# Two-layer trunk with token mixers and routed 32-expert feed-forward

A Trainium2 kernel in raw Bass, and a series of changes to it. Each change is traced through the code, then its result is given.

The kernel runs one instruction block per engine, ordered by counting semaphores, over two layers that each hold a mixer (`even`, `odd`) and a mixture of `NE` = 32 experts. The sync engine streams `w_gate`, `w_up` and `w_down` into a ring of nine slots; experts run three to a turn, nine turns in a loop, and experts 27 to 31 unrolled. For each expert the PE forms gate and up products in `GU` with the 512 hidden columns cut into four pieces on four 32-partition groups, the Scalar engine applies Silu, and the Vector engine multiplies into `hh` and transposes it in 32x32 blocks into `hhT`. The PE's `down` contracts `hhT` with `w_down` into `YB`, the Scalar engine copies that to `yy`, and `scatter` adds it to the residual held in PSUM banks 0 to 3. A `further` loop repeats this for experts that hold more than `CAP` = 32 tokens.

## The inputs

The reference program's inputs, by name, type and shape:

~~~text
x: float32 [1, 256, 1024]
even_w_in: float32 [1, 1024, 2560]
even_w_out: float32 [1, 1024, 1024]
gmlp_w_s: float32 [1, 8, 128, 128]
gmlp_b_s: float32 [1, 8, 128]
gmlp_v_gain: float32 [1, 8, 64]
odd_w_in: float32 [1, 1024, 3072]
odd_conv_w: float32 [1, 3, 1024]
odd_w_out: float32 [1, 1024, 1024]
norm_mix: float32 [2, 1024]
norm_ffn: float32 [2, 1024]
router_group: float32 [2, 1024, 4]
router_expert: float32 [2, 4, 1024, 8]
w_gate: float32 [2, 32, 1024, 512]
w_up: float32 [2, 32, 1024, 512]
w_down: float32 [2, 32, 512, 1024]
norm_final: float32 [1024]
~~~

## The kernel

This version passes the check below. Parts that the changes do not touch are left out, as marked.

~~~python
from contextlib import ExitStack, contextmanager
import concourse.bass as bass
from concourse import mybir
F32 = mybir.dt.float32
F32R = mybir.dt.float32r
I32 = mybir.dt.int32
ALU = mybir.AluOpType
ACT = mybir.ActivationFunctionType
AX_X = mybir.AxisListType.X
P = 128
D = 1024
S = 256
TT = S // P
K = D // P
HK = K // 2
HD = 64
NH = 8
G = 4
EG = 8
NE = G * EG
FF = 512
CAP = 32
NP = P // CAP
FP = FF // NP
DP = D // NP
CONV = 3
EPS = 1e-6
BIG = 1e30
LINEAR = 40.0
RING = 9
LAG = 2
SLOT = 4096
TRI = 3
TRIS = -(-NE // TRI)
TURNS = TRIS - 2
CHUNKS = 2
KC = K // CHUNKS
MAX_MORE = (S - 1) // CAP
MAX_TOTAL = 2 * S // CAP
L_EVEN = 0
EARLY = TURNS * TRI
PER_MOE = 3 * NE - 2
L_MOE = [7, 7 + PER_MOE + 8]
L_ODD = 7 + PER_MOE
L_GAIN = L_MOE[1] + PER_MOE
def trunk(nc, x_in, even_w_in, even_w_out, gmlp_w_s, gmlp_b_s, gmlp_v_gain, odd_w_in, odd_conv_w,
          odd_w_out, norm_mix, norm_ffn, router_group, router_expert, w_gate, w_up, w_down,
          norm_final, out):
    with ExitStack() as ctx:
        def sb(name, cols, dt=F32, rows=P):
            return ctx.enter_context(nc.sbuf_tensor(name, [rows, cols], dt))
        def sem(name):
            return ctx.enter_context(nc.semaphore(name))
        def sb_halves(name, cols, pieces=1):
            with ExitStack() as first:
                halves = [first.enter_context(nc.sbuf_tensor(f"{name}_halves{i}", [P, cols // pieces], F32R))
# ... lines 57 to 84 left out
        PAD = CONV - 1
# ... lines 86 to 102 left out
        TAIL = 6
# ... lines 104 to 115 left out
        HALO = NE // 2
# ... lines 117 to 138 left out
        psum = ctx.enter_context(nc.psum_tensor("psum", [P, 8, 512], F32))
        bank = [psum[:, i, :] for i in range(8)]
        GU, YB, BA, BB = bank[4], bank[5], bank[6], bank[7]
# ... lines 142 to 172 left out
        o_ready = sem("o_ready")
        pc_ready, pc_taken = sem("pc_ready"), sem("pc_taken")
        ph_ready, y_made = sem("ph_ready"), sem("y_made")
        pb_ready = sem("pb_ready")
        logits_ready, tops_ready, exps_ready = sem("logits_ready"), sem("tops_ready"), sem("exps_ready")
        chosen_ready, rank_ready, extra_ready = sem("chosen_ready"), sem("rank_ready"), sem("extra_ready")
        sel_ready, gathered, xg_ready = sem("sel_ready"), sem("gathered"), sem("xg_ready")
        wsel_ready, cmb_turned, cmb_ready = sem("wsel_ready"), sem("cmb_turned"), sem("cmb_ready")
        gu_ready, silu_ready, h_ready = sem("gu_ready"), sem("silu_ready"), sem("h_ready")
        hhT_ready, y_ready, yy_ready = sem("hhT_ready"), sem("y_ready"), sem("yy_ready")
        xs = [{n: sem(f"x{n}{l}") for n in (
            "landed", "gate", "sel", "gathered", "xg", "gu", "silu", "h", "hhT", "turned", "evac", "y", "yy", "done")}
            for l in range(2)]
        block = ctx.enter_context(nc.Block())
        def slot(n):
            return ring[:, (n % RING) * SLOT:(n % RING + 1) * SLOT]
        def wide(n):
            return slot(n).rearrange("p (k f) -> p k f", k=K)
        def tall(n):
            return slot(n).rearrange("p (j d) -> p j d", j=4)
        def lo_slot(n):
            return slot_halves[n % RING][:, :]
        def hi_slot(n):
            return lo_slot(n - LAG)
# ... lines 197 to 209 left out
        def is_split(n):
            return L_EVEN <= n < L_MOE[0] or L_ODD <= n < L_MOE[1]
        def split_number(n):
            return n - L_EVEN if n < L_MOE[0] else L_MOE[0] - L_EVEN + n - L_ODD
        def wait_landed(eng, n, turns=0):
            eng.wait_ge(landed[n % RING], (turns + (n // RING + (n % RING > 0))) * 16)
        @contextmanager
        def further(eng):
            total = eng.value_load(extra[0:1, 2 * NE:2 * NE + 1], min_val=0, max_val=MAX_TOTAL)
            @contextmanager
            def each():
                with eng.Fori(0, NE) as e:
                    blocks = eng.value_load(extra[0:1, bass.ds(e, 1)], min_val=0, max_val=MAX_MORE)
                    before = eng.value_load(extra[0:1, bass.ds(e + NE, 1)], min_val=0, max_val=MAX_TOTAL)
                    with eng.If(blocks > 0):
                        with eng.Fori(0, blocks) as r:
                            yield e, r, before + r + 1
                    eng.nop()
            each.total = total
            with eng.If(total > 0):
                yield each
            eng.nop()
        def after(l, e):
            return e + (NE * l + 1)
        def rest_entry(l, e):
            return L_MOE[l] + 3 * e - 2
        def after_z(l, e):
            return e + ((NE + 1) * l + 2)
        def after_chunk(l, T, q):
            return T * CHUNKS + (CHUNKS * TRIS * l + q + 1)
        @block.sync
        def _(sp):
            def load(n, src, dst):
                sp.dma_start(dst, src).then_inc(landed[n % RING], 16)
            def fill(n, src, dst):
                former = n - RING
                if is_split(former + LAG):
                    former += LAG
                if former >= 0:
                    sp.wait_ge(*used_up(former))
                load(n, src, dst)
            def cols(w, c):
                return w[:, c * 512:(c + 1) * 512].rearrange("(p k) f -> p k f", k=K)
            def outrows(w, r):
                return w[r * 512:(r + 1) * 512, :].rearrange("(j p) d -> p j d", p=P)
            def load_early(l, i):
                w = (w_gate, w_up)[i][l, EARLY].rearrange("(p k) f -> p k f", k=K)
                for half in range(2):
                    sp.dma_start(early[i][half].rearrange("p (k f) -> p k f", k=HK),
                                 w[:, HK * half:HK * (half + 1), :]).then_inc(early_landed[i], 16)
            def expert(l, b, i):
                e = b * TRI + i
                for mat, (w, used) in enumerate(((w_gate, gate_used), (w_up, gu_ready), (w_down, y_ready))):
                    n = L_MOE[l] + 3 * i + mat
                    src = w[l, e].rearrange("(p j) d -> p j d", p=P) if mat == 2 else \
                        w[l, e].rearrange("(p k) f -> p k f", k=K)
                    dst = tall(n) if mat == 2 else wide(n)
                    if isinstance(b, int):
                        if (l, i, mat) == (0, TRI - 1, 1):
                            sp.wait_ge(even_lo, 6)
                            load_early(l, 0)
                        fill(n, src, dst)
                    else:
                        sp.wait_ge(used, after(l, e - TRI) if mat == 0 else after(l, e - TRI))
                        load(n, src, dst)
            def experts(l):
# ... lines 276 to 281 left out
                load_early(l, 1)
                with sp.Fori(1, TURNS) as b:
                    for i in range(TRI):
                        expert(l, b, i)
                for e in range(EARLY, NE):
                    n = rest_entry(l, e)
                    if e != EARLY:
                        fill(n, w_gate[l, e].rearrange("(p k) f -> p k f", k=K), wide(n))
                        fill(n + 1, w_up[l, e].rearrange("(p k) f -> p k f", k=K), wide(n + 1))
                    fill(n + 2, w_down[l, e].rearrange("(p j) d -> p j d", p=P), tall(n + 2))
                X = xs[l]
                sp.wait_ge(extra_ready, l + 1)
                with further(sp) as each:
                    with each() as (e, r, n):
                        for mat, w in enumerate((w_gate, w_up, w_down)):
                            sp.wait_ge(X[("done", "gate", "gu")[mat]], n)
                            if mat < 2:
                                src = w[l, e].rearrange("(p k) f -> p k f", k=K)
                                dst = xb.rearrange("p (k f) -> p k f", k=K)
                            else:
                                src = w[l, e].rearrange("(p j) d -> p j d", p=P)
                                dst = xb.rearrange("p (j d) -> p j d", j=4)
                            sp.dma_start(dst, src).then_inc(X["landed"], 16)
            def small_loads():
                sp.dma_start(rows[0:24, :], odd_conv_w[0].rearrange("c (j p) -> (c j) p", p=P)).then_inc(smalls_loaded[2], 16)
                sp.dma_start(rows[24:28, :], gmlp_v_gain[0].rearrange("(j a) d -> j (a d)", a=2)).then_inc(smalls_loaded[3], 16)
                for l in range(2):
                    sp.dma_start(rgraw[:, l], router_group[l].rearrange("(p k) g -> p k g", k=K)).then_inc(smalls_loaded[5], 16)
                    sp.dma_start(reraw[:, l], router_expert[l].rearrange("g (p k) e -> p g k e", k=K)).then_inc(smalls_loaded[6], 16)
            for t in range(TT):
                sp.dma_start(x[:, t, :], x_in[0, t * P:(t + 1) * P, :]).then_inc(x_loaded[t], 16)
            sp.dma_start(gains[:, 0:4:2, :], norm_mix.rearrange("n (p k) -> p n k", k=K)).then_inc(smalls_loaded[0], 16)
            sp.dma_start(gains[:, 1:4:2, :], norm_ffn.rearrange("n (p k) -> p n k", k=K)).then_inc(smalls_loaded[1], 16)
            for n, c in enumerate((2, 3, 4, 1, 0)):
                if n == 0:
                    for half in range(2):
                        ks = slice(HK * half, HK * (half + 1))
                        sp.dma_start(wide(L_EVEN)[:, ks, :], cols(even_w_in[0], c)[:, ks, :]).then_inc(first_landed[half], 16)
                    small_loads()
                else:
# ... lines 322 to 336 left out
        def _(pool):
            steps = [0]
            def link(ins):
                steps[0] += 1
                ins.then_inc(pool_step, 1)
                pool.wait_ge(pool_step, steps[0])
            def ramp(t, base, step, chan, op, fill):
                link(pool.affine_select(out=t[:, :], in_=t[:, :], compare_op=op, fill=fill, base=base,
                                        pattern=[[step, P]], channel_multiplier=chan))
# ... lines 346 to 364 left out
            for i in (5, 6):
                pool.wait_ge(smalls_loaded[i], 32)
            for l in range(2):
                pool.tensor_copy(rw[:, l, :, 0:G], rgraw[:, l])
# ... lines 369 to 372 left out
        def _(act):
# ... lines 374 to 402 left out
            def norm(n):
                if n == 2:
                    weight_hi(L_ODD, 0)
                roots(n)
                if n == 2:
                    weight_hi(L_ODD, 1)
                act.wait_ge(rstd_ready, TT * (n + 1))
                act.activation(hn[:, 1, HK:].rearrange("p k q -> p q k"),
                               x[:, 1, :].rearrange("p (q k) -> p q k", k=K)[:, :, HK:],
                               ACT.Copy, scale=rstd[:, 1:2]).then_inc(hn_act, 1)
                if n == 0:
                    act.wait_ge(smalls_loaded[0], 16)
                    act.wait_ge(smalls_loaded[1], 16)
                    weight_hi(L_EVEN, 0)
                if n % 2 == 0:
                    for j in range(4):
                        act.wait_ge(turned, 4 * n + j + 1)
                        for kk in range(2):
                            k = 2 * j + kk
                            last = act.activation(hT_hi[:, k, :], bank[4 + j][:, kk * S:(kk + 1) * S], ACT.Copy,
                                                  scale=gains[:, n, k:k + 1])
                        last.then_inc(hi_made, 1)
                    if n == 0:
                        weight_hi(L_EVEN, 1)
                    return
                for j in (1, 3):
                    act.wait_ge(turned, 4 * n + j + 1)
                    for kk in range(2):
                        k = 2 * j + kk
                        last = act.activation(hT[:, k, :], bank[4 + j][:, kk * S:(kk + 1) * S], ACT.Copy,
                                              scale=gains[:, n, k:k + 1])
                    last.then_inc(hT_act, 1)
                preload(ACT.Exp)
            def even():
                L = L_EVEN
                def hi(i):
                    for half in range(2):
                        weight_hi(L + i, half)
                hi(1)
                for j in range(2):
                    act.wait_ge(q_ready, j + 1)
                    act.activation(qT[:, 2 * j:2 * j + 2, :], bank[j][:, :].rearrange("p (j t) -> p j t", j=2),
                                   ACT.Copy, scale=HD ** -0.5).then_inc(q_taken, 1)
                hi(2)
                hi(3)
                def logs(h0):
                    for h in range(h0, h0 + 4):
                        act.wait_ge(clip_ready, h + 1)
                        ins = act.activation(att[h % 4], att[h % 4], ACT.Exp)
                        if h < h0 + 3:
                            link(ins)
                    link(ins)
                    for h in range(h0, h0 + 4):
                        act.activation(att[h % 4], att[h % 4], ACT.Ln, bias=1.0).then_inc(ln_ready, 1)
                def weights(h0):
                    for h in range(h0, h0 + 4):
                        blk = att[h % 4].rearrange("p (b t) -> p b t", b=3)
                        act.wait_ge(low_ready, h + 1)
                        act.activation(blk[:, 0:3:2, :], blk[:, 0:3:2, :], ACT.Exp)
                        act.activation(att[h % 4][:, P:2 * P], bank[h % 4][:, P:2 * P], ACT.Exp).then_inc(a_ready, 1)
                logs(0)
                hi(4)
                weights(0)
                for t in range(TT):
                    act.wait_ge(v_ready, t + 1)
                    act.activation(v[:, t, :], bank[6 + t][:, :], ACT.Gelu).then_inc(v_gelu, 1)
                hi(5)
                act.wait_ge(ssv_ready, 1)
                act.activation(ssv[:, :], ssv[:, :], ACT.Sqrt, bias=eps[:, 0:1], scale=1.0 / HD).then_inc(stdv_ready, 1)
                act.wait_ge(z_ready, NH)
                act.dma_start(ws, gmlp_w_s[0].rearrange("g t s -> t g s")).then_inc(ws_loaded, 16)
                for a in range(2):
                    src = gmlp_b_s[0].rearrange("(j a) t -> a j t", a=2)[a]
                    act.dma_start(bs[64 * a:64 * a + 64], src.partition_broadcast(HD)).then_inc(bs_loaded, 16)
                logs(4)
                for j in range(2):
                    act.wait_ge(u_ready, j + 1)
                    act.activation(uT[:, 2 * j:2 * j + 2, :], bank[4 + j][:, :].rearrange("p (j t) -> p j t", j=2),
                                   ACT.Gelu).then_inc(u_gelu, 1)
                weights(4)
                for j in range(4):
                    act.wait_ge(gate_made, j + 1)
                    act.activation(mix_hi[0][:, j, :], uT[:, j, :], ACT.Copy).then_inc(even_hi, 1)
                act.wait_ge(av_taken, 1)
                act.activation(mix_hi[0][:, 4:6, :], att_out, ACT.Copy).then_inc(even_hi, 1)
                act.wait_ge(av_ready, 2)
                act.activation(mix_hi[0][:, 6:8, :], bank[4][:, :].rearrange("p (j t) -> p j t", j=2),
                               ACT.Copy).then_inc(even_hi, 1)
                hi(6)
            def odd():
                L = L_ODD
# ... lines 494 to 496 left out
                def c_copy(s):
                    if s:
                        act.wait_ge(y_made, 2)
                    for j in range(2):
                        act.wait_ge(pc_ready, 2 * s + j + 1)
                        act.activation(cbuf[:, 2 * j:2 * j + 2, :], bank[j][:, :].rearrange("p (j t) -> p j t", j=2),
                                       ACT.Copy).then_inc(pc_taken, 1)
                def mixer_hi(s):
                    for j in range(2):
                        act.wait_ge(mix_made, 2 * s + j + 1)
                        act.activation(mix_hi[1][:, 4 * s + 2 * j:4 * s + 2 * j + 2, :], cv[:, 2 * j:2 * j + 2, :],
                                       ACT.Copy).then_inc(mix_hi_made, 1)
                hi(1)
                c_copy(0)
# ... lines 511 to 515 left out
                hi(5)
                hi(6)
                mixer_hi(1)
                hi(7)
            def expert(l, e):
                act.wait_ge(gu_ready, after(l, e))
                act.activation(sg, GU[:, 0:FP], ACT.Silu).then_inc(silu_ready, 1)
                act.wait_ge(cmb_turned, after(l, e))
                act.activation(cmb, BB[:, 0:S], ACT.Copy).then_inc(cmb_ready, 1)
                act.wait_ge(y_ready, after(l, e))
                act.activation(yy, YB[:, 0:DP], ACT.Copy).then_inc(yy_ready, 1)
            def moe(l):
                act.wait_ge(tops_ready, l + 1)
                for t in range(TT):
                    act.activation(gs[:, t, :], lg[:, t, 0:G], ACT.Exp, bias=gneg[:, t:t + 1], accum_out=gsum[:, t:t + 1])
                    last = act.activation(ex[:, t, :], ml[:, t, 0:NE], ACT.Exp, bias=eneg[:, t:t + 1])
                last.then_inc(exps_ready, 1)
                preload(ACT.Silu)
                with act.Fori(0, TURNS) as b:
                    for i in range(TRI):
                        expert(l, b * TRI + i)
                for e in range(TURNS * TRI, NE):
                    expert(l, e)
                X = xs[l]
                act.wait_ge(extra_ready, l + 1)
                with further(act) as each:
                    with each() as (e, r, n):
                        act.wait_ge(X["gu"], n)
                        act.activation(sg, GU[:, 0:FP], ACT.Silu).then_inc(X["silu"], 1)
                        act.wait_ge(X["turned"], n)
                        act.activation(cmb, BB[:, 0:S], ACT.Copy).then_inc(X["evac"], 1)
                        act.wait_ge(X["y"], n)
                        act.activation(yy, YB[:, 0:DP], ACT.Copy).then_inc(X["yy"], 1)
                    act.wait_ge(X["done"], each.total + 1)
                    preload(ACT.Sqrt)
            norm(0)
            even()
            norm(1)
            moe(0)
            norm(2)
# ... lines 556 to 566 left out
        def _(dve):
# ... lines 568 to 572 left out
            def update(n, t):
                dve.wait_ge(o_ready, (TT + 1) * ((n - 1) // 2) + (t + 1 if n % 2 else TT + 1))
                src = psum[:, 2 * t:2 * t + 2, :] if n % 2 else psum[:, 0:NP, DP * t:DP * (t + 1)]
                xt = x[:, t, :].rearrange("p (c d) -> p c d", c=2 if n % 2 else NP)
                if n % 2:
                    dve.tensor_tensor(xt, src, xt, ALU.add).then_inc(x_ready, 1)
                else:
                    dve.tensor_copy(xt, src).then_inc(x_ready, 1)
            def weight_lo(n, half):
                c = slice(SLOT // 2 * half, SLOT // 2 * (half + 1))
                dve.wait_ge(w_hi, 2 * split_number(n) + half + 1)
                dve.tensor_tensor(lo_slot(n)[:, c], slot(n)[:, c], hi_slot(n)[:, c].bitcast(F32),
                                  ALU.subtract).then_inc(w_lo, 1)
            def norm(n):
                if n == 2:
                    for t in range(TT):
                        update(n, t)
                for t in range(TT):
                    if n % 2:
                        update(n, t)
                    dve.wait_ge(std_ready, TT * n + t + 1)
                    dve.reciprocal(rstd[:, t:t + 1], ssq[:, t:t + 1]).then_inc(rstd_ready, 1)
                    dve.wait_ge(rstd_ready, TT * n + t + 1)
                    ks = slice(0, K) if t == 0 else slice(0, HK)
                    dve.tensor_scalar(hn[:, t, ks].rearrange("p k q -> p q k"),
                                      x[:, t, :].rearrange("p (q k) -> p q k", k=K)[:, :, ks],
                                      rstd[:, t:t + 1], None, ALU.mult).then_inc(hn_dve, 1)
                if n % 2 == 0:
                    weight_lo(L_EVEN if n == 0 else L_ODD, 0)
                if n == 0:
                    dve.wait_ge(smalls_loaded[0], 16)
                    dve.wait_ge(smalls_loaded[1], 16)
                    dve.wait_ge(turned, 4)
                if n % 2 == 0:
                    for j in range(4):
                        dve.wait_ge(hi_made, 2 * n + j + 1)
                        for kk in range(2):
                            k = 2 * j + kk
                            last = dve.scalar_tensor_tensor(out=hT_lo[n // 2][:, k, :], in0=bank[4 + j][:, kk * S:(kk + 1) * S],
                                                            scalar=gains[:, n, k:k + 1], in1=hT_hi[:, k, :].bitcast(F32),
                                                            op0=ALU.mult, op1=ALU.subtract)
                        last.then_inc(lo_made, 1)
                    weight_lo(L_EVEN if n == 0 else L_ODD, 1)
                    return
                for j in (0, 2):
                    dve.wait_ge(turned, 4 * n + j + 1)
                    dve.tensor_tensor(hT[:, 2 * j:2 * j + 2, :], bank[4 + j][:, :].rearrange("p (k t) -> p k t", k=2),
                                      gains[:, n, 2 * j:2 * j + 2].unsqueeze(2).to_broadcast([P, 2, S]),
                                      ALU.mult).then_inc(hT_dve, 1)
            def even():
                L = L_EVEN
                def lo(i):
                    for half in range(2):
# ... lines 626 to 638 left out
                def softplus(h0):
                    for h in range(h0, h0 + 4):
# ... lines 641 to 643 left out
                        dve.tensor_tensor(blk, blk, below[:, :].unsqueeze(1).to_broadcast([P, 2, P]),
                                          ALU.mult).then_inc(sp_ready, 1)
                def lows(h0):
                    for h in range(h0, h0 + 4):
# ... lines 648 to 659 left out
                for t in range(TT):
                    dve.wait_ge(v_gelu, t + 1)
                    link(dve.tensor_tensor(vsq, v[:, t, :], v[:, t, :], ALU.mult))
                    ins = dve.tensor_reduce(ssv[:, NH * t:NH * (t + 1)], vsq.rearrange("p (g c) -> p g c", g=NH),
                                            AX_X, ALU.add)
                    ins.then_inc(ssv_ready, 1) if t == TT - 1 else link(ins)
                dve.wait_ge(stdv_ready, 1)
                link(dve.reciprocal(rsv[:, :], ssv[:, :]))
                for t in range(TT):
                    vg = v[:, t, :].rearrange("p (g c) -> p g c", g=NH)
                    dve.tensor_tensor(vg, vg, rsv[:, NH * t:NH * (t + 1)].unsqueeze(2).to_broadcast([P, NH, HD]),
                                      ALU.mult).then_inc(vn_ready, 1)
                dve.wait_ge(av_ready, 1)
                dve.wait_ge(router_ready, 1)
# ... lines 674 to 678 left out
                for j in range(2):
                    dve.tensor_tensor(ws[:, 4 * j:4 * j + 4, :], bank[6 + j][:, :].rearrange("p (g t) -> p g t", g=4),
                                      upto[:, :].unsqueeze(1).to_broadcast([P, 4, P]), ALU.mult).then_inc(ws_ready, 1)
                lows(4)
                dve.wait_ge(bs_loaded, 32)
                dve.wait_ge(u_gelu, 2)
                dve.wait_ge(cols_ready, 1)
                def gated_lo(j):
                    dve.wait_ge(even_hi, j + 1)
                    dve.tensor_tensor(mix_lo[0][:, j, :], uT[:, j, :], mix_hi[0][:, j, :].bitcast(F32),
                                      ALU.subtract).then_inc(even_lo, 1)
                for j in range(4):
                    if j % 2 == 0:
# ... lines 692 to 694 left out
                    link(dve.scalar_tensor_tensor(out=mixed.rearrange("p (c t) -> p c t", c=2), in0=g3,
                                                  scalar=colsT[:, 24 + j:25 + j],
                                                  in1=bs[:, j, :].unsqueeze(1).to_broadcast([P, 2, P]),
                                                  op0=ALU.mult, op1=ALU.add))
                    dve.tensor_tensor(uT[:, j, :], mixed, uT[:, j, :], ALU.mult).then_inc(gate_made, 1)
                    if j:
                        gated_lo(j - 1)
# ... lines 702 to 709 left out
            def odd():
                L = L_ODD
# ... lines 712 to 766 left out
            def route(l):
# ... lines 768 to 793 left out
                dve.tensor_scalar(eneg, top8[:, :, 0:1].rearrange("p t o -> p (t o)"), -1.0, None,
                                  ALU.mult).then_inc(tops_ready, 1)
                pos3 = pos[:, :].rearrange("p (t e) -> p t e", t=TT)[:, :, 0:NE]
                dve.wait_ge(rank_ready, l + 1)
# ... lines 798 to 820 left out
                    link(dve.tensor_tensor(dst[:, HALO:], src[:, HALO:], src[:, HALO - step:HALO - step + NE], ALU.add))
                    step, n = 2 * step, n + 1
                total = sums[n % 2]
                link(dve.tensor_copy(extra[:, 0:NE], more))
                link(dve.tensor_tensor(extra[:, NE:2 * NE], total[:, HALO:], more, ALU.subtract))
                link(dve.tensor_copy(extra[:, 2 * NE:], total[:, HALO + NE - 1:]))
                dve.sem_inc(extra_ready, 1)
            def at(e, t):
                return (e + t * (NE + 1))
            def turn_h():
                return dve.transpose(hhT.rearrange("p (j c) -> p j c", j=NP), hh.rearrange("p (q j) -> p j q", j=NP))
            def select(l, T):
                for i in range(TRI):
                    for t in range(TT):
                        c = at(T * TRI + i, t)
                        last = dve.tensor_scalar(sel[:, t, CAP * i:CAP * (i + 1)], count[:, 0:CAP],
                                                 pos[:, bass.ds(c, 1)], None, ALU.is_equal)
                last.then_inc(sel_ready, 1)
            def weigh(l, e):
                for t in range(TT):
# ... lines 841 to 845 left out
            def gather(l, T):
                for q in range(CHUNKS):
                    dve.wait_ge(gathered, after_chunk(l, T, q))
                    b = (BA, BB)[q % 2]
                    dve.tensor_tensor(xg[:, KC * q:KC * (q + 1), :],
                                      b[:, 0:KC * TRI * CAP].rearrange("p (k c) -> p k c", k=KC),
                                      gains[:, 2 * l + 1, KC * q:KC * (q + 1)].unsqueeze(2).to_broadcast([P, KC, TRI * CAP]),
                                      ALU.mult).then_inc(xg_ready, 1)
            def expert(l, T, i, last_turn=False, last=False):
                e = T * TRI + i
                if i == 0 and not last_turn:
                    select(l, T + 1)
                dve.wait_ge(gu_ready, after(l, e))
                dve.wait_ge(silu_ready, after(l, e))
                dve.tensor_tensor(hh, GU[:, FP:2 * FP], sg, ALU.mult).then_inc(h_ready, 1)
                dve.wait_ge(h_ready, after(l, e))
                turn_h().then_inc(hhT_ready, 1)
                if i == TRI - 1:
                    gather(l, T + 1)
                if not last:
                    dve.wait_ge(cmb_turned, after(l, e))
                    weigh(l, e + 1)
            def moe(l):
                dve.memset(cmb, 0.0).then_inc(cmb_ready, 1)
                dve.memset(yy, 0.0).then_inc(yy_ready, 1)
                fillers()
                route(l)
                select(l, 0)
                expert_weights(l)
                weigh(l, 0)
                gather(l, 0)
                more_blocks(l)
                with dve.Fori(0, TURNS) as b:
                    for i in range(TRI):
                        expert(l, b, i)
                for e in range(TURNS * TRI, NE):
                    expert(l, e // TRI, e % TRI, last_turn=e // TRI == TRIS - 1, last=e == NE - 1)
                X = xs[l]
                with further(dve) as each:
                    with each() as (e, r, n):
                        dve.wait_ge(X["done"], n)
                        for t in range(TT):
                            c = at(e, t)
                            ranks = count[:, bass.ds((r + 1) * CAP, CAP)]
                            dve.tensor_scalar(sel[:, t, 0:CAP], ranks, pos[:, bass.ds(c, 1)], None, ALU.is_equal)
                            last = dve.tensor_scalar(wsel[:, t, :].rearrange("p (n c) -> p n c", n=NP),
                                                     ranks.unsqueeze(1).to_broadcast([P, NP, CAP]),
                                                     pos[:, bass.ds(c, 1)], cw[:, bass.ds(c, 1)], ALU.is_equal, ALU.mult)
                        last.then_inc(X["sel"], 1)
                        dve.wait_ge(X["gathered"], n)
                        dve.tensor_tensor(xg[:, :, 0:CAP], BA[:, 0:K * CAP].rearrange("p (k c) -> p k c", k=K),
                                          gains[:, 2 * l + 1, :].unsqueeze(2).to_broadcast([P, K, CAP]),
                                          ALU.mult).then_inc(X["xg"], 1)
                        dve.wait_ge(X["gu"], n)
                        dve.wait_ge(X["silu"], n)
                        dve.tensor_tensor(hh, GU[:, FP:2 * FP], sg, ALU.mult).then_inc(X["h"], 1)
                        dve.wait_ge(X["h"], n)
                        turn_h().then_inc(X["hhT"], 1)
                    dve.wait_ge(X["done"], each.total + 1)
                    dve.tensor_copy(more[:, 0:1], more[:, 0:1])
            dve.wait_ge(consts_ready, 1)
            for t in range(TT):
                dve.wait_ge(x_loaded[t], 16)
            norm(0)
            even()
            norm(1)
            moe(0)
            norm(2)
            odd()
            norm(3)
            moe(1)
            dve.wait_ge(std_ready, 4 * TT + 1)
            link(dve.reciprocal(rstd[:, :], ssq[:, :]))
            wait_landed(dve, L_GAIN)
            for t in range(TT):
                dve.scalar_tensor_tensor(out=fin[:, t, :].rearrange("p (c d) -> p c d", c=NP),
                                         in0=psum[:, 0:NP, DP * t:DP * (t + 1)], scalar=rstd[:, t:t + 1],
                                         in1=slot(L_GAIN)[:, 0:D].rearrange("p (c d) -> p c d", c=NP),
                                         op0=ALU.mult, op1=ALU.mult).then_inc(final_ready, 1)
        @block.tensor
        def _(pe):
            def norm(n):
                def turn(t):
                    for j in range(4):
                        for kk in range(2):
                            last = pe.transpose(bank[4 + j][:, kk * S + t * P:kk * S + (t + 1) * P],
                                                hn[:, t, 2 * j + kk, :], ident[:, :])
                        if t:
                            last.then_inc(turned, 1)
                pe.wait_ge(hn_dve, TT * n + 1)
                turn(0)
                if n % 2:
                    pe.wait_ge(x_ready, TT * n)
                    for t in range(TT):
                        for part in range(NP):
                            pe.matmul(bank[part][:, DP * t:DP * (t + 1)], ident[:, :], x[:, t, DP * part:DP * (part + 1)],
                                      start=t == 0, stop=False, skip_group_check=True)
                pe.wait_ge(hn_dve, TT * n + 2)
                pe.wait_ge(hn_act, n + 1)
                turn(1)
# ... lines 946 to 948 left out
            PAIRS = ((0, 0), (0, 1), (1, 0))
# ... lines 950 to 952 left out
            def channels(n, banks, ready):
# ... lines 954 to 958 left out
                for ks in ((range(HK), range(HK, K)) if first else (range(K),)):
                    if first:
                        pe.wait_ge(w_lo, 2 * split_number(n) + ks[0] // HK + 1)
                    for c in range(4):
                        for k in ks:
                            if first and c == 0 and k % 2 == 0:
                                pe.wait_ge(lo_made, 4 * l + k // 2 + 1)
                            for a, b in PAIRS:
                                last = pe.matmul(bank[banks[c // 2]][:, (c % 2) * S:(c % 2 + 1) * S],
# ... lines 968 to 1001 left out
            def even():
                L = L_EVEN
# ... lines 1004 to 1069 left out
                values(4, 4)
                project_out(L + 5, 0, lambda j: pe.wait_ge(even_lo, j + 1 if j < 4 else 4 + (j - 2) // 2))
            def odd():
                L = L_ODD
# ... lines 1074 to 1085 left out
            def gate_up(w_of, block_of, lo):
                for k in range(K):
                    for part in range(NP):
                        last = pe.matmul(GU[CAP * part:CAP * (part + 1), lo:lo + FP], block_of(k),
                                         w_of(k)[:, FP * part:FP * (part + 1)], start=k == 0, stop=k == K - 1)
                return last
            def down(w):
                for f in range(NP):
                    for part in range(NP):
                        last = pe.matmul(YB[CAP * part:CAP * (part + 1), 0:DP], hhT[:, CAP * f:CAP * (f + 1)],
                                         w[:, f, DP * part:DP * (part + 1)], start=f == 0, stop=f == NP - 1)
                return last
            def scatter():
                for t in range(TT):
                    for part in range(NP):
                        r = slice(CAP * part, CAP * (part + 1))
                        last = pe.matmul(bank[part][:, DP * t:DP * (t + 1)], cmb[r, P * t:P * (t + 1)], yy[r, :],
                                         start=False, stop=False, skip_group_check=True)
                return last
            def turn_wsel():
                for t in range(TT):
                    last = pe.transpose(BB[:, P * t:P * (t + 1)], wsel[:, t, :], ident[:, :])
                return last
            def gather(l, T):
                pe.wait_ge(sel_ready, T + (TRIS * l + 1))
                for q in range(CHUNKS):
                    if q >= 2:
                        pe.wait_ge(xg_ready, after_chunk(l, T, q - 2))
                    b = (BA, BB)[q % 2]
                    for kk in range(KC):
                        for t in range(TT):
                            last = pe.matmul(b[:, kk * TRI * CAP:(kk + 1) * TRI * CAP], hn[:, t, KC * q + kk, :],
                                             sel[:, t, :], start=t == 0, stop=t == TT - 1)
                    last.then_inc(gathered, 1)
            def expert(l, T, i, rest=False):
                e = T * TRI + i
                n, turns = (rest_entry(l, e), 0) if rest else (L_MOE[l] + 3 * i, T)
                block_of = lambda k: xg[:, k, CAP * i:CAP * (i + 1)]
                for mat, used in enumerate((gate_used, gu_ready)):
                    if rest and e == EARLY:
                        pe.wait_ge(early_landed[mat], 32 * (l + 1))
                        halves = [w.rearrange("p (k f) -> p k f", k=HK) for w in early[mat]]
                        w_of = lambda k: halves[k // HK][:, k % HK, :]
                    else:
                        wait_landed(pe, n + mat, turns)
                        w_of = lambda k: wide(n + mat)[:, k, :]
                    gate_up(w_of, block_of, FP * mat).then_inc(used, 1)
                    if mat == (0 if rest and e == NE - 1 else 1):
                        pe.wait_ge(yy_ready, after_z(l, e - 1))
                        pe.wait_ge(cmb_ready, after_z(l, e - 1))
                        scatter()
                        pe.wait_ge(wsel_ready, after(l, e))
                        turn_wsel().then_inc(cmb_turned, 1)
                if i == TRI - 1:
                    pe.wait_ge(cmb_ready, after_z(l, e))
                    gather(l, T + 1)
                    pe.wait_ge(xg_ready, after_chunk(l, T + 1, 0))
                pe.wait_ge(hhT_ready, after(l, e))
                wait_landed(pe, n + 2, turns)
                down(tall(n + 2)).then_inc(y_ready, 1)
                if i == TRI - 1:
                    pe.wait_ge(xg_ready, after_chunk(l, T + 1, CHUNKS - 1))
            def moe(l):
                pe.wait_ge(router_ready, 1)
                for t in range(TT):
                    for k in range(K):
                        if t == 0:
                            wait_hT(2 * l + 1, k)
                        last = pe.matmul(bank[4][:, (G + NE) * t:(G + NE) * (t + 1)], hT[:, k, P * t:P * (t + 1)],
                                         rw[:, l, k, :], start=k == 0, stop=k == K - 1)
                last.then_inc(logits_ready, 1)
                pe.wait_ge(chosen_ready, l + 1)
                b = bank[5]
                pe.matmul(b[:, 0:NE], below[:, :], chosen[:, 0, :], start=True, stop=True)
                pe.matmul(b[:, NE:2 * NE], ones[:, :], chosen[:, 0, :], start=True, stop=False)
                pe.matmul(b[:, NE:2 * NE], below[:, :], chosen[:, 1, :], start=False, stop=True)
                for t in range(TT):
                    last = pe.matmul(b[:, 2 * NE:3 * NE], ones[:, :], chosen[:, t, :], start=t == 0, stop=t == TT - 1)
                last.then_inc(rank_ready, 1)
                gather(l, 0)
                pe.wait_ge(xg_ready, after_chunk(l, 0, CHUNKS - 1))
                with pe.Fori(0, TURNS) as T:
                    for i in range(TRI):
                        expert(l, T, i)
                for e in range(TURNS * TRI, NE):
                    expert(l, e // TRI, e % TRI, rest=True)
                pe.wait_ge(yy_ready, after_z(l, NE - 1))
                pe.wait_ge(cmb_ready, after_z(l, NE - 1))
                X = xs[l]
                scatter().then_inc(o_ready, 1)
                pe.wait_ge(extra_ready, l + 1)
                with further(pe) as each:
                    xw, xt = xb.rearrange("p (k f) -> p k f", k=K), xb.rearrange("p (j d) -> p j d", j=4)
                    pe.sem_inc(X["done"], 1)
                    with each() as (e, r, n):
                        pe.wait_ge(X["sel"], n)
                        for k in range(K):
                            for t in range(TT):
                                last = pe.matmul(BA[:, CAP * k:CAP * (k + 1)], hn[:, t, k, :], sel[:, t, 0:CAP],
                                                 start=t == 0, stop=t == TT - 1)
                        last.then_inc(X["gathered"], 1)
                        pe.wait_ge(X["xg"], n)
                        for mat in range(2):
                            pe.wait_ge(X["landed"], n * 48 - 16 * (2 - mat))
                            gate_up(lambda k: xw[:, k, :], lambda k: xg[:, k, 0:CAP], FP * mat).then_inc(X[("gate", "gu")[mat]], 1)
                        turn_wsel().then_inc(X["turned"], 1)
                        pe.wait_ge(X["evac"], n)
                        pe.wait_ge(X["hhT"], n)
                        pe.wait_ge(X["landed"], n * 48)
                        down(xt).then_inc(X["y"], 1)
                        pe.wait_ge(X["yy"], n)
                        scatter().then_inc(X["done"], 1)
            pe.wait_ge(consts_ready, 1)
            norm(0)
            even()
            norm(1)
            moe(0)
# ... lines 1203 to 1206 left out
NAMES = ("x", "even_w_in", "even_w_out", "gmlp_w_s", "gmlp_b_s", "gmlp_v_gain", "odd_w_in", "odd_conv_w",
         "odd_w_out", "norm_mix", "norm_ffn", "router_group", "router_expert", "w_gate", "w_up", "w_down",
         "norm_final")
def kernel(**inputs):
# ... lines 1211 to 1215 left out
    for name in NAMES:
        a = np.ascontiguousarray(inputs[name])
        arrays[f"in_{name}"] = a
        args.append(nc.dram_tensor(f"in_{name}", a.shape, mybir.dt.from_np(a.dtype), kind="ExternalInput").ap())
    args.append(nc.dram_tensor("out", (1, S, D), F32, kind="ExternalOutput").ap())
# ... lines 1221 to 1223 left out
~~~

## The check

Each version is built for the chip and then run in the instruction-level simulator with its race detector on. The run must end, and the outputs must be finite and agree with the reference within bounds. A version can fail by a data race (a PSUM bank conflict among them), a semaphore race, a deadlock, NaN or inf, wrong values, a read of memory that it has not written, or a refusal by the build. The simulator fills memory that was never written with NaN and refuses most reads of bytes that still belong to an earlier tile.

## Change 1, to the kernel above

~~~diff
--- before.py
+++ after.py
@@ -179,9 +179,9 @@
         sel_ready, gathered, xg_ready = sem("sel_ready"), sem("gathered"), sem("xg_ready")
         wsel_ready, cmb_turned, cmb_ready = sem("wsel_ready"), sem("cmb_turned"), sem("cmb_ready")
         gu_ready, silu_ready, h_ready = sem("gu_ready"), sem("silu_ready"), sem("h_ready")
-        hhT_ready, y_ready, yy_ready = sem("hhT_ready"), sem("y_ready"), sem("yy_ready")
+        h_turned, hhT_ready, y_ready, yy_ready = sem("h_turned"), sem("hhT_ready"), sem("y_ready"), sem("yy_ready")
         xs = [{n: sem(f"x{n}{l}") for n in (
-            "landed", "gate", "sel", "gathered", "xg", "gu", "silu", "h", "hhT", "turned", "evac", "y", "yy", "done")}
+            "landed", "gate", "sel", "gathered", "xg", "gu", "silu", "h", "turned", "evac", "y", "yy", "done")}
             for l in range(2)]
         block = ctx.enter_context(nc.Block())
         def slot(n):
@@ -261,7 +261,7 @@
                 e = b * TRI + i
                 for mat, (w, used) in enumerate(((w_gate, gate_used), (w_up, gu_ready), (w_down, y_ready))):
                     n = L_MOE[l] + 3 * i + mat
-                    src = w[l, e].rearrange("(p j) d -> p j d", p=P) if mat == 2 else \
+                    src = w[l, e].rearrange("(j p) d -> p j d", p=P) if mat == 2 else \
                         w[l, e].rearrange("(p k) f -> p k f", k=K)
                     dst = tall(n) if mat == 2 else wide(n)
                     if isinstance(b, int):
@@ -288,7 +288,7 @@
                     if e != EARLY:
                         fill(n, w_gate[l, e].rearrange("(p k) f -> p k f", k=K), wide(n))
                         fill(n + 1, w_up[l, e].rearrange("(p k) f -> p k f", k=K), wide(n + 1))
-                    fill(n + 2, w_down[l, e].rearrange("(p j) d -> p j d", p=P), tall(n + 2))
+                    fill(n + 2, w_down[l, e].rearrange("(j p) d -> p j d", p=P), tall(n + 2))
                 X = xs[l]
                 sp.wait_ge(extra_ready, l + 1)
                 with further(sp) as each:
@@ -299,7 +299,7 @@
                                 src = w[l, e].rearrange("(p k) f -> p k f", k=K)
                                 dst = xb.rearrange("p (k f) -> p k f", k=K)
                             else:
-                                src = w[l, e].rearrange("(p j) d -> p j d", p=P)
+                                src = w[l, e].rearrange("(j p) d -> p j d", p=P)
                                 dst = xb.rearrange("p (j d) -> p j d", j=4)
                             sp.dma_start(dst, src).then_inc(X["landed"], 16)
             def small_loads():
@@ -522,6 +522,8 @@
                 act.activation(sg, GU[:, 0:FP], ACT.Silu).then_inc(silu_ready, 1)
                 act.wait_ge(cmb_turned, after(l, e))
                 act.activation(cmb, BB[:, 0:S], ACT.Copy).then_inc(cmb_ready, 1)
+                act.wait_ge(h_turned, after(l, e))
+                act.activation(hhT, BA[:, 0:P], ACT.Copy).then_inc(hhT_ready, 1)
                 act.wait_ge(y_ready, after(l, e))
                 act.activation(yy, YB[:, 0:DP], ACT.Copy).then_inc(yy_ready, 1)
             def moe(l):
@@ -543,7 +545,8 @@
                         act.wait_ge(X["gu"], n)
                         act.activation(sg, GU[:, 0:FP], ACT.Silu).then_inc(X["silu"], 1)
                         act.wait_ge(X["turned"], n)
-                        act.activation(cmb, BB[:, 0:S], ACT.Copy).then_inc(X["evac"], 1)
+                        act.activation(cmb, BB[:, 0:S], ACT.Copy)
+                        act.activation(hhT, BA[:, 0:P], ACT.Copy).then_inc(X["evac"], 1)
                         act.wait_ge(X["y"], n)
                         act.activation(yy, YB[:, 0:DP], ACT.Copy).then_inc(X["yy"], 1)
                     act.wait_ge(X["done"], each.total + 1)
@@ -827,8 +830,6 @@
                 dve.sem_inc(extra_ready, 1)
             def at(e, t):
                 return (e + t * (NE + 1))
-            def turn_h():
-                return dve.transpose(hhT.rearrange("p (j c) -> p j c", j=NP), hh.rearrange("p (q j) -> p j q", j=NP))
             def select(l, T):
                 for i in range(TRI):
                     for t in range(TT):
@@ -858,8 +859,6 @@
                 dve.wait_ge(gu_ready, after(l, e))
                 dve.wait_ge(silu_ready, after(l, e))
                 dve.tensor_tensor(hh, GU[:, FP:2 * FP], sg, ALU.mult).then_inc(h_ready, 1)
-                dve.wait_ge(h_ready, after(l, e))
-                turn_h().then_inc(hhT_ready, 1)
                 if i == TRI - 1:
                     gather(l, T + 1)
                 if not last:
@@ -899,8 +898,6 @@
                         dve.wait_ge(X["gu"], n)
                         dve.wait_ge(X["silu"], n)
                         dve.tensor_tensor(hh, GU[:, FP:2 * FP], sg, ALU.mult).then_inc(X["h"], 1)
-                        dve.wait_ge(X["h"], n)
-                        turn_h().then_inc(X["hhT"], 1)
                     dve.wait_ge(X["done"], each.total + 1)
                     dve.tensor_copy(more[:, 0:1], more[:, 0:1])
             dve.wait_ge(consts_ready, 1)
@@ -1106,6 +1103,8 @@
                 for t in range(TT):
                     last = pe.transpose(BB[:, P * t:P * (t + 1)], wsel[:, t, :], ident[:, :])
                 return last
+            def turn_h():
+                return pe.transpose(BA[:, 0:P], hh, ident[:, :])
             def gather(l, T):
                 pe.wait_ge(sel_ready, T + (TRIS * l + 1))
                 for q in range(CHUNKS):
@@ -1140,6 +1139,8 @@
                     pe.wait_ge(cmb_ready, after_z(l, e))
                     gather(l, T + 1)
                     pe.wait_ge(xg_ready, after_chunk(l, T + 1, 0))
+                pe.wait_ge(h_ready, after(l, e))
+                turn_h().then_inc(h_turned, 1)
                 pe.wait_ge(hhT_ready, after(l, e))
                 wait_landed(pe, n + 2, turns)
                 down(tall(n + 2)).then_inc(y_ready, 1)
@@ -1188,9 +1189,10 @@
                         for mat in range(2):
                             pe.wait_ge(X["landed"], n * 48 - 16 * (2 - mat))
                             gate_up(lambda k: xw[:, k, :], lambda k: xg[:, k, 0:CAP], FP * mat).then_inc(X[("gate", "gu")[mat]], 1)
-                        turn_wsel().then_inc(X["turned"], 1)
+                        turn_wsel()
+                        pe.wait_ge(X["h"], n)
+                        turn_h().then_inc(X["turned"], 1)
                         pe.wait_ge(X["evac"], n)
-                        pe.wait_ge(X["hhT"], n)
                         pe.wait_ge(X["landed"], n * 48)
                         down(xt).then_inc(X["y"], 1)
                         pe.wait_ge(X["yy"], n)
~~~

The change moves the transpose of `hh` from a Vector engine block transpose to a PE transpose into `BA` that the Scalar engine copies to `hhT`, and loads `w_down` with its rows in `(j p)` order. Two things are to be checked: whether `down` pairs each slice of `hhT` with the matching rows of `w_down`, and whether `BA` is free of gathered data whenever `turn_h` writes it.

`gate_up` puts hidden column `128 * part + q` of token slot `c` at partition `32 * part + c`, column `q`, and `hh` keeps that layout. The PE transpose moves it to partition `q`, column `32 * part + c` of `BA`, and the copy keeps it so in `hhT`. Slice `f` in `down` therefore holds hidden columns 128f to 128f + 127, and `(j p)` puts rows 128f + p at `w[:, f]` in all three loads. The pairs match.

At `i == TRI - 1`, chunk 0 of `gather(l, T + 1)` fills `BA`, and `pe.wait_ge(xg_ready, after_chunk(l, T + 1, 0))` stands before `turn_h`. At `i` = 0 and 1 the wait for the preceding gather's last chunk has passed. The Scalar engine's read of `BA` raises `hhT_ready`, which the PE awaits before any later write. Its write of `hhT` awaits `h_turned`, behind the preceding `down`; the Trainium skill's TensorE page has matmuls complete in program order. In `further`, `X["xg"]` precedes `turn_h` and `X["evac"]` follows the copy, so `BA` is free there too.

Verdict: it passes the check.

Result: the version passed the check.

## Change 2, on top of change 1

~~~diff
--- before.py
+++ after.py
@@ -261,7 +261,7 @@
                 e = b * TRI + i
                 for mat, (w, used) in enumerate(((w_gate, gate_used), (w_up, gu_ready), (w_down, y_ready))):
                     n = L_MOE[l] + 3 * i + mat
-                    src = w[l, e].rearrange("(j p) d -> p j d", p=P) if mat == 2 else \
+                    src = w[l, e].rearrange("(p j) d -> p j d", p=P) if mat == 2 else \
                         w[l, e].rearrange("(p k) f -> p k f", k=K)
                     dst = tall(n) if mat == 2 else wide(n)
                     if isinstance(b, int):
~~~

The change returns the `w_down` source in the sync block's `expert` to the `(p j)` row order and leaves the other two `w_down` loads in `(j p)` order. Two things are to be checked: whether the rows that `tall(n)` receives there match the order in which `hhT` holds the hidden columns, and whether each reload of `tall(n)` still follows the `y_ready` count of its last reader.

The Scalar engine copies the PE transpose of `hh`, so partition `p`, column `CAP * f + c` of `hhT` holds hidden column 128f + p. `down` contracts `hhT[:, CAP * f:CAP * (f + 1)]` with `w[:, f, ...]` over the partitions. The `(p j)` source now puts row 4p + f of `w_down` at partition `p`, piece `f`. The two indices agree only where 127f = 3p, which is p = 0 with f = 0 and p = 127 with f = 3: 2 rows of 512. The loop `sp.Fori(1, TURNS)` alone loads experts 3 to 26 this way, 24 of the 32 in each layer.

Both orders move the same 512 rows into the same `tall(n)`. Inside that loop the reload waits for `y_ready` at `after(l, e - TRI)`, and `down` raises it once per expert; expert `e - 3` has the same `i` and so the same slot, and is its last reader. No race or stall arises. The run ends, but these experts multiply hidden values by other columns' weights, and `scatter` adds the wrong sums to the residual.

Verdict: it gives wrong values.

Result: the version gave wrong values.

~~~text
output 0 (1, 256, 1024): relative error 3.948e-01 (under 2e-2 is asked for); farthest at (0, 6, 777): 2.0508358478546143 for -0.31618544459342957
~~~

## Change 3, on top of change 1

~~~diff
--- before.py
+++ after.py
@@ -288,7 +288,7 @@
                     if e != EARLY:
                         fill(n, w_gate[l, e].rearrange("(p k) f -> p k f", k=K), wide(n))
                         fill(n + 1, w_up[l, e].rearrange("(p k) f -> p k f", k=K), wide(n + 1))
-                    fill(n + 2, w_down[l, e].rearrange("(j p) d -> p j d", p=P), tall(n + 2))
+                    fill(n + 2, w_down[l, e].rearrange("(p j) d -> p j d", p=P), tall(n + 2))
                 X = xs[l]
                 sp.wait_ge(extra_ready, l + 1)
                 with further(sp) as each:
@@ -299,7 +299,7 @@
                                 src = w[l, e].rearrange("(p k) f -> p k f", k=K)
                                 dst = xb.rearrange("p (k f) -> p k f", k=K)
                             else:
-                                src = w[l, e].rearrange("(j p) d -> p j d", p=P)
+                                src = w[l, e].rearrange("(p j) d -> p j d", p=P)
                                 dst = xb.rearrange("p (j d) -> p j d", j=4)
                             sp.dma_start(dst, src).then_inc(X["landed"], 16)
             def small_loads():
~~~

The change returns the `w_down` loads of the remaining experts and of the `further` blocks to `(p j)` row order, while `expert` in the sync block keeps `(j p)`. Two things are to be checked: whether `tall(n + 2)` for experts from `EARLY` on holds rows in the order of `hhT`, and whether `xb` as read by `down(xt)` does so in every `further` block.

The loop `for e in range(EARLY, NE)` covers experts 27 to 31, since `EARLY` is 9 * 3, and fills `tall(n + 2)` with `n = rest_entry(l, e)`. The PE's `expert` with `rest=True` takes the same `n` and calls `down(tall(n + 2))`. Slice `f` of `hhT` holds hidden column 128f + p at partition `p`, because the PE transposed the whole of `hh`. The `(p j)` source puts row 4p + f there. These agree only at p = 0, f = 0 and at p = 127, f = 3, so 510 of 512 rows meet another column's value. Five experts in each layer produce wrong `yy`, and they are unrolled, so every run executes them.

`xb` takes `w_down` in the same `(p j)` order, while `hhT` in `further` is again the copy of a PE transpose. Each block that runs has the same mismatch in `down(xt)`; a block runs only where `total > 0`, and the first place needs no such condition. Sizes, waits and increments are unchanged, so the run ends. Tokens routed to experts 27 to 31 carry wrong sums into the output.

Verdict: it gives wrong values.

Result: the version gave wrong values.

~~~text
output 0 (1, 256, 1024): relative error 1.560e-01 (under 2e-2 is asked for); farthest at (0, 77, 531): 1.9964088201522827 for -0.023318946361541748
~~~
